# Two transformer layers on 512 tokens with full, linear and sparse attention

A Trainium2 kernel in raw Bass, and a series of changes to it. Each change is traced through the code, then its result is given.

`SP` streams weight items into four `raw` slots; most are then split into a high and a low F32R part, and `PE` forms most projections from three products per chunk into one of eight PSUM banks. Layer 0 runs latent attention over head pairs, and the second layer runs gated linear attention over four heads, sparse attention over top-scored keys, and a mixture over stored key and value rows. `PE`, `SC`, `VE`, `GP` and `SP` each hold a list of operations, and `Engine.do` returns a token of semaphore and count that later operations wait on. `Slots` hands out banks and scratch pieces together with the tokens of their last users. Scratch lives in `L`, whose columns are handed out again at each `phase()`, where the four compute engines wait for each other's counts.

## The inputs

The reference program's inputs, by name, type and shape:

~~~text
x: float32 [1, 512, 1024]
l0_norm: float32 [1024]
l0_w_in: float32 [1024, 1728]
l0_q_norm: float32 [384]
l0_w_uq: float32 [384, 1536]
l0_kv_norm: float32 [256]
l0_w_ukv: float32 [256, 2048]
l0_w_out: float32 [1024, 1024]
l1_norm: float32 [1024]
l1_w_in: float32 [1024, 4096]
l1_conv_w: float32 [3, 3072]
l1_conv_b: float32 [3072]
l1_filt_w1: float32 [33, 64]
l1_filt_b1: float32 [64]
l1_filt_w2: float32 [64, 64]
l1_filt_b2: float32 [64]
l1_filt_w3: float32 [64, 64]
l1_filt_b3: float32 [64]
l1_filt_w4: float32 [64, 4096]
l1_filt_freq: float32 [64]
l1_filt_bias: float32 [2, 1024]
l1_w_out: float32 [1024, 1024]
final_norm: float32 [1024]
c_2: float32 [1, 1024]
w_ada_2: float32 [1, 1024, 6144]
b_ada_2: float32 [1, 6144]
norm1_g_2: float32 [1, 1024]
w_in_2: float32 [1, 1024, 7000]
gla_w_gate_up_2: float32 [1, 16, 512]
gla_b_gate_2: float32 [1, 512]
gla_norm_g_2: float32 [1, 1024]
dsa_kv_norm_g_2: float32 [1, 256]
dsa_w_uk_2: float32 [1, 8, 128, 256]
dsa_w_uv_2: float32 [1, 8, 256, 128]
w_branch_a_2: float32 [1, 1024, 1024]
w_branch_b_2: float32 [1, 1024, 1024]
w_out_2: float32 [1, 1024, 1024]
norm2_g_2: float32 [1, 1024]
peer_w_q_2: float32 [1, 1024, 2048]
peer_sub_keys_1_2: float32 [1, 128, 128]
peer_sub_keys_2_2: float32 [1, 128, 128]
peer_u_2: float32 [1, 16384, 1024]
peer_v_2: float32 [1, 16384, 1024]
final_norm_g_2: float32 [1024]
~~~

## The kernel

This version passes the check below. Parts that the changes do not touch are left out, as marked.

~~~python
from contextlib import ExitStack
from types import CellType, FunctionType
import numpy as np
import concourse.bass as bass
from concourse import mybir
F32 = mybir.dt.float32
F32R = mybir.dt.float32r
U32 = mybir.dt.uint32
ALU = mybir.AluOpType
ACT = mybir.ActivationFunctionType
AXX = mybir.AxisListType.X
P = 128
T = 512
NT = 4
EPS = 1e-6
ITEM = 2048
GLA_H = 4
H = 8
NEG = -1e30
FILL = -1e38
TAKEN = -3e38
AHEAD = 3
CT = 16
VEC = {}
# ... lines 25 to 30 left out
NVEC = _at
CONST = {"ident": (0, 128), "ones": (128, 128), "iota": (256, 128), "rel": (384, 512), "reset": (896, 512)}
NCONST = 1408
def bound(fn):
    cells = tuple(CellType(c.cell_contents) for c in fn.__closure__ or ())
    return FunctionType(fn.__code__, fn.__globals__, fn.__name__, fn.__defaults__, cells)
class Engine:
    def __init__(self, sem):
        self.sem, self.n, self.seen, self.ops, self.open = sem, 0, {}, [], False
    def wait(self, *tokens):
        for tok in tokens:
            if tok is None:
                continue
            sem, value = tok
            if self.seen.get(sem.name, 0) < value:
                self.seen[sem.name] = value
                self.ops.append(lambda e, s=sem, v=value: e.wait_ge(s, v))
    def do(self, fn, *tokens, sig=True):
        self.wait(*tokens)
        fn = bound(fn)
        if sig:
            self.n += 1
            self.ops.append(lambda e, f=fn, s=self.sem: f(e).then_inc(s, 1))
        else:
            self.ops.append(fn)
        self.open = not sig
        return (self.sem, self.n)
    def now(self):
        assert not self.open
        return (self.sem, self.n) if self.n else None
    def run(self, e):
        for op in self.ops:
            op(e)
class Slots:
    def __init__(self, aps):
        self.free = [(ap, ()) for ap in aps]
    def take(self):
        return self.free.pop(0)
    def give(self, ap, *tokens):
        self.free.append((ap, tokens))
def build(nc, ins, out):
    ctx = ExitStack()
    with ctx:
        def sb(name, n, dt=F32):
            return ctx.enter_context(nc.sbuf_tensor(name, [P, n], dt))
        def sem(name):
            return ctx.enter_context(nc.semaphore(name))
        PE, SC, VE, GP, SP = (Engine(sem(n)) for n in ("s_pe", "s_act", "s_dve", "s_pool", "s_sp"))
        raw = sb("raw", 4 * ITEM)
        whl = sb("whl", 4 * ITEM, F32R)
        xhl = sb("xhl", 8192, F32R)
        yhl = sb("yhl", 8192, F32R)
        XT = sb("XT", 4096)
        cst = sb("cst", NCONST)
        vec = sb("vec", NVEC)
        ada = sb("ada", 48)
        mod = sb("mod", 16)
        sc8 = sb("sc8", 8)
        skT = sb("skT", 256)
        LN = 14400
        L = sb("L", LN)
        banks = Slots([ctx.enter_context(nc.psum_tensor(f"bank{i}", [P, 512], F32))[:, :] for i in range(8)])
        def C(name):
            o, n = CONST[name]
            return cst[:, o:o + n]
        def V(name, j):
            o, _ = VEC[name]
            return vec[:, o + j:o + j + 1]
        def F(ap):
            return ap.bitcast(F32)
        ident, ones, iota = C("ident"), C("ones"), C("iota")
        class Local:
            def __init__(self):
                self.at = 0
            def __call__(self, n):
                ap = L[:, self.at:self.at + n]
                self.at += n
                assert self.at <= LN, self.at
                return ap
        def phase():
            toks = [e.now() for e in (PE, SC, VE, GP)]
            for e in (PE, SC, VE, GP):
                e.wait(*toks)
            return Local()
        s_tap = sem("s_tap")
        taps = [0]
        def tap(name, ap):
            if "tap" not in ins:
                return
            toks = [e.now() for e in (PE, SC, VE, GP)]
            d = nc.dram_tensor("tap_" + name, list(ap.shape), F32, kind="ExternalOutput").ap()
            ins["tap"].append("tap_" + name)
            SP.wait(*toks)
            SP.ops.append(lambda e: e.dma_start(d, ap).then_inc(s_tap, 16))
            taps[0] += 16
            for e in (PE, SC, VE, GP, SP):
                e.wait((s_tap, taps[0]))
        s_in = [sem(f"s_in{i}") for i in range(6)]
        def load(i, dst, src, *tokens):
            SP.wait(*tokens)
            SP.ops.append(lambda e: e.dma_start(dst, src).then_inc(s_in[i], 16))
        load(0, XT[:, :].rearrange("p (k t) -> p k t", k=8), ins["xT"].rearrange("(k p) t -> p k t", p=P))
        load(1, cst[:, 0:384], ins["consts"][:, 0:384])
        load(2, vec[:, :], ins["vecs"])
        tk_x, tk_c, tk_v = (s_in[0], 16), (s_in[1], 16), (s_in[2], 16)
        items = []
        for i in range(8):
            items.append(("l0_in", ins["l0_in"][i], ITEM, True))
        for i in range(4):
            items.append(("uq", ins["l0_uq"][i], 1536, True))
            items.append(("ukv", ins["l0_ukv"][i], 1024, True))
            for j in range(6):
                items.append(("ada", ins["w_ada"][6 * i + j], ITEM, False))
        for i in range(4):
            items.append(("l0_out", ins["l0_out"][i], ITEM, True))
        items.append(("small", ins["w_small"], ITEM, True))
        for h in range(GLA_H):
            for j in range(3):
                items.append(("gla", ins["w_gla"][3 * h + j], ITEM, True))
        for i in range(4):
            items.append(("za", ins["w_za"][i], ITEM, True))
            items.append(("ba", ins["w_ba"][i], ITEM, True))
        items.append(("dkv", ins["w_dkv"][0], ITEM, True))
        for i in range(2):
            items.append(("iq", ins["w_iq"][i], ITEM, True))
        for i in range(4):
            if i % 2 == 0:
                items.append(("ukuv", ins["w_ukuv"][i // 2], ITEM, False))
            items.append(("dq", ins["w_dq"][i], ITEM, True))
        for i in range(4):
            items.append(("zb", ins["w_zb"][i], ITEM, True))
            items.append(("bb", ins["w_bb"][i], ITEM, True))
        for i in range(4):
            items.append(("w_out", ins["w_out"][i], ITEM, True))
        for i in range(8):
            items.append(("pq", ins["w_pq"][i], ITEM, True))
        NG = 32
        for g in range(AHEAD):
            items += [("U", ins["U"][2 * g + j], ITEM, True) for j in range(2)]
        for g in range(NG):
            items += [("V", ins["V"][2 * g + j], ITEM, True) for j in range(2)]
# ... lines 172 to 177 left out
        def pump():
            while state["dma"] < len(items) and raw_free[state["dma"] % 4] is not None:
                i = state["dma"]
                r = i % 4
                name, src, n, _ = items[i]
                SP.wait(*raw_free[r])
                raw_free[r] = None
                SP.ops.append(lambda e, r=r, n=n, src=src: e.dma_start(
                    raw[:, r * ITEM:r * ITEM + n], src).then_inc(s_raw[r], 16))
                landed[i] = (s_raw[r], 16 * (i // 4 + 1))
                state["dma"] += 1
# ... lines 189 to 221 left out
        def take(name):
            i = state["use"]
            assert items[i][0] == name, (items[i][0], name)
            while state["conv"] <= min(i + 1, len(items) - 1):
                before = state["conv"]
                convert()
                if state["conv"] == before:
                    break
            assert i in ready
            state["use"] += 1
            return (i,) + ready.pop(i)
        def done(item, *tokens):
            i, _, _, _, where = item
            if items[i][3]:
                whl_free[where] = tokens
            else:
                raw_free[where] = tokens
                pump()
        pump()
        def mm(bank, lhsT, rhs, start, stop, *tokens, sig=False):
            return PE.do(lambda e: e.matmul(bank, lhsT, rhs, start=start, stop=stop, skip_group_check=True),
                         *tokens, sig=sig)
        def mm3(o, a, b, nk, *tokens):
            PE.wait(*tokens)
            for k in range(nk):
                (ah, al), (bh, bl) = a(k), b(k)
                mm(o, ah, bh, k == 0, False)
                mm(o, ah, bl, False, False)
                tok = mm(o, al, bh, False, k == nk - 1, sig=k == nk - 1)
            return tok
        def split(hi, lo, src, tok, *waits):
            th = SC.do(lambda e: e.activation(hi, src, ACT.Copy), tok, *waits)
            tl = VE.do(lambda e: e.tensor_tensor(lo, src, F(hi), ALU.subtract), tok, th, *waits)
            return th, tl
        def hl(base, n):
            def at(k, a=0, b=T):
                return base[:, k * T + a:k * T + b], base[:, n + k * T + a:n + k * T + b]
            return at
        X = hl(xhl, 4096)
        Y = hl(yhl, 4096)
        def wchunk(item, nk, width, c):
            _, hi, lo, _, _ = item
            def at(k):
                o = k * width + c * P
                return hi[:, o:o + P], lo[:, o:o + P]
            return at
        def bank():
            return banks.take()
        def projT(item, c, src, nk=8, width=256, *tokens):
            b, free = bank()
            tok = mm3(b, wchunk(item, nk, width, c), lambda k: src(k), nk, *item[3], *free, *tokens)
            return b, tok
        def rstd(sq_src, nk, width, r, sq, *tokens):
            b, free = bank()
            PE.wait(*free)
            sqs = Slots([sq[:, 0:T], sq[:, T:2 * T]])
            for k in range(nk):
                s, fr = sqs.take()
                src = sq_src(k)
                t = SC.do(lambda e, s=s, src=src: e.activation(s, src, ACT.Square), *tokens, *fr)
                tp = mm(b, ones, s, k == 0, k == nk - 1, t, tk_c, sig=True)
                sqs.give(s, tp)
            t0 = VE.do(lambda e: e.tensor_scalar(r, b, 1.0 / width, EPS, ALU.mult, ALU.add), tp, *tokens)
            banks.give(b, t0)
            t = SC.do(lambda e: e.activation(r, r, ACT.Sqrt), t0)
            return VE.do(lambda e: e.reciprocal(r, r), t)
        loc = Local()
        cq, ckv, kpe, gate = loc(1536), loc(1024), loc(512), loc(4096)
        rt, tmp = loc(T), loc(1024)
        rope = cst[:, 384:1408]
        load(3, rope, ins["rope"])
        tk_r = (s_in[3], 16)
        cosT, sinT = rope[:, 0:T], rope[:, T:2 * T]
        def x_at(k):
            return XT[:, k * T:(k + 1) * T]
        def norm_into(dst, src, nk, r, tr, gain, tmps, *tokens):
            toks = []
            tm = Slots([tmps[:, 0:T], tmps[:, T:2 * T]])
            for k in range(nk):
                t_, fr = tm.take()
                hi, lo = dst(k)
                a = VE.do(lambda e, k=k, t_=t_: e.scalar_tensor_tensor(t_, src(k), gain(k), r, ALU.mult, ALU.mult),
                          tr, tk_v, *fr, *tokens)
                th, tl = split(hi, lo, t_, a)
                tm.give(t_, th, tl)
                toks = [th, tl]
            return toks
        tr = rstd(x_at, 8, 1024, rt, tmp, tk_x)
        tX = norm_into(X, x_at, 8, rt, tr, lambda k: V("l0_norm", k), tmp, tr)
        it = None
        t_l = None
        for ch in range(15):
# ... lines 314 to 318 left out
            if ch < 5:
                dst = cq[:, ch * T:(ch + 1) * T] if ch < 3 else ckv[:, (ch - 3) * T:(ch - 2) * T]
                t = SC.do(lambda e, d=dst, b=b: e.activation(d, b, ACT.Copy), tok)
                banks.give(b, t)
                t_l = t
            elif ch == 5:
                t_k = VE.do(lambda e, b=b: e.tensor_tensor(kpe, b, cosT, ALU.mult), tok, tk_r)
                banks.give(b, t_k)
            elif ch == 6:
                t2 = VE.do(lambda e, b=b: e.tensor_tensor(tmp[:, 0:T], b, sinT, ALU.mult), tok, tk_r, *tX)
                banks.give(b, t2)
                t_k = VE.do(lambda e: e.tensor_tensor(kpe, kpe, tmp[:, 0:T], ALU.add), t2, t_k)
            else:
                g = gate[:, (ch - 7) * T:(ch - 6) * T]
                t = SC.do(lambda e, g=g, b=b: e.activation(g, b, ACT.Silu), tok)
                banks.give(b, t)
        last_pe = tok
        CQ = hl(xhl, 2560)
        CK = lambda k, a=0, b_=T: CQ(k + 3, a, b_)
        tr = rstd(lambda k: cq[:, k * T:(k + 1) * T], 3, 384, rt, tmp, t_l, t_k)
        t1 = norm_into(CQ, lambda k: cq[:, k * T:(k + 1) * T], 3, rt, tr, lambda k: V("l0_q_norm", k), tmp, tr, last_pe)
        tr = rstd(lambda k: ckv[:, k * T:(k + 1) * T], 2, 256, rt, tmp, *t1)
        t2 = norm_into(CK, lambda k: ckv[:, k * T:(k + 1) * T], 2, rt, tr, lambda k: V("l0_kv_norm", k), tmp, tr)
        silc = sc8[:, 0:8]
        o_, n_ = VEC["c_2"]
        t_c = SC.do(lambda e: e.activation(silc, vec[:, o_:o_ + 8], ACT.Silu), tk_v)
        adab, free = bank()
        PE.wait(*free)
        class Attn:
            def __init__(self, loc, causal, scale):
                self.causal, self.scale = causal, scale
                self.P = [Slots([loc((qt + 1) * P if causal else T)]) for qt in range(NT)]
                self.PT = Slots([loc(4 * T)])
                self.st = Slots([loc(4) for _ in range(8)])
            def scores(self, parts, bias=None, *tokens):
                rows = []
                for qt in range(NT):
                    n = (qt + 1) * P if self.causal else T
                    b, free = bank()
                    PE.wait(*free, *tokens)
                    for j, (q, k) in enumerate(parts):
                        ts = mm(b[:, 0:n], q(qt * P, (qt + 1) * P), k(n), j == 0, j == len(parts) - 1,
                                sig=j == len(parts) - 1)
                    p, pf = self.P[qt].take()
                    st, sf = self.st.take()
                    pn = p[:, 0:n]
                    if bias is None:
                        tm = VE.do(lambda e, b=b, st=st: e.tensor_reduce(st[:, 0:1], b, AXX, ALU.max, negate=True),
                                   ts, *sf)
                        tm = VE.do(lambda e, st=st: e.tensor_scalar(st[:, 1:2], st[:, 0:1], self.scale, None,
                                                                    ALU.mult), tm)
                        te = SC.do(lambda e, pn=pn, b=b, st=st: e.activation(
                            pn, b, ACT.Exp, bias=st[:, 1:2], scale=self.scale, accum_out=st[:, 2:3]), tm, *pf)
                        banks.give(b, te)
                    else:
                        bb, tb, bfree = bias(qt)
                        t0 = VE.do(lambda e, pn=pn, b=b, bb=bb, n=n: e.scalar_tensor_tensor(
                            pn, b[:, 0:n], self.scale, bb, ALU.mult, ALU.add), ts, tb, *pf)
                        banks.give(b, t0)
                        bfree(t0)
                        tm = VE.do(lambda e, pn=pn, st=st: e.tensor_reduce(st[:, 1:2], pn, AXX, ALU.max,
                                                                           negate=True), t0, *sf)
                        te = SC.do(lambda e, pn=pn, st=st: e.activation(
                            pn, pn, ACT.Exp, bias=st[:, 1:2], scale=1.0, accum_out=st[:, 2:3]), tm)
                    ti = VE.do(lambda e, st=st: e.reciprocal(st[:, 3:4], st[:, 2:3]), te)
                    tn = VE.do(lambda e, pn=pn, st=st: e.tensor_scalar(pn, pn, st[:, 3:4], None, ALU.mult), ti)
                    self.st.give(st, tn)
                    rows.append((p, tn))
                return rows
            def values(self, rows, v, *tokens):
                pt, ptf = self.PT.take()
                ptv = pt.rearrange("p (c q) -> p c q", c=4)
# ... lines 391 to 409 left out
                o, free = bank()
                PE.wait(*free, *toks, *tokens)
                for c in range(4):
                    a = c * P if self.causal else 0
# ... lines 414 to 427 left out
        def evac(dst, b, tok, *waits, eng=None):
            if eng is VE:
                t = VE.do(lambda e: e.tensor_copy(dst, b), tok, *waits)
            else:
                t = SC.do(lambda e: e.activation(dst, b, ACT.Copy), tok, *waits)
            banks.give(b if b.shape[1] == 512 else b, t)
            return t
        pend = []
        def finish_l0(job):
            rows, vh, hd, tv, rel = job
            o, to = attn.values(rows, vh, tv)
            og = tmpo[:, (hd % 2) * T:(hd % 2 + 1) * T]
            t = VE.do(lambda e: e.tensor_tensor(og, o, gate_keep[:, hd * T:(hd + 1) * T], ALU.mult), to,
                      *ogfree[hd % 2])
            banks.give(o, t)
            hi, lo = Y(hd)
            th, tl = split(hi, lo, og, t)
            ogfree[hd % 2] = (th, tl)
            if rel:
                rel(to)
            return th, tl
        tmpo = L[:, 7680:8704]
        ogfree = [(), ()]
        for pr in range(4):
# ... lines 452 to 468 left out
            for c in range(2):
                b, tok = projT(it, c, CK, 2, 512, *t2)
                tkk = evac(kb[:, c * T:(c + 1) * T], b, tok, *kf)
            vb, vf = vv.take()
            for tt2 in range(2):
                b, free = bank()
                PE.wait(*free)
                _, hi, lo, _, _ = it
                for half in range(2):
                    qt = 2 * tt2 + half
                    first = half == 0
                    for k in range(2):
# ... lines 481 to 485 left out
                        tok = mm(o, a[1], w[0], False, k == 1 and half == 1, sig=k == 1 and half == 1)
                tv = evac(vb[:, tt2 * 512:(tt2 + 1) * 512], b, tok, *vf, eng=VE)
            done(it, tok)
            for j in range(2):
                hd = 2 * pr + j
                o64 = 64 * j
                rows = attn.scores(
                    [(lambda a, b, j=j: qb[:, j * T + a:j * T + b], lambda n, j=j: kb[:, j * T:j * T + n]),
                     (lambda a, b, o=o64: pb[o:o + 64, a:b], lambda n, o=o64: kpe_keep[o:o + 64, 0:n])],
                    None, tq, tp, tkk)
                for q_ in range(3):
                    ia = take("ada")
                    i0 = 6 * pr + 3 * j + q_
                    src = ia[1]
                    for c in range(2):
                        for k in range(8):
                            ta_ = mm(adab[:, 2 * i0 + c:2 * i0 + c + 1], src[:, k * 256 + c * P:k * 256 + (c + 1) * P],
                                     silc[:, k:k + 1], i0 == 0 and c == 0 and k == 0, False, *ia[3], t_c,
                                     sig=k == 7)
                    done(ia, ta_)
                rel = None
                tO = finish_l0((rows, lambda c, j=j, vb=vb: vb[:, c * 256 + j * P:c * 256 + (j + 1) * P], hd, tv, rel))
            e_pe = PE.now()
            qn.give(qb, e_pe)
            kn.give(kb, e_pe)
            qp.give(pb, e_pe)
            vv.give(vb, e_pe)
        o_, n_ = VEC["b_ada_2"]
        t_ada = VE.do(lambda e: e.tensor_tensor(ada[:, :], adab[:, 0:48], vec[:, o_:o_ + 48], ALU.add), ta_, tk_v)
        banks.give(adab, t_ada)
        def AD(part, k):
            return ada[:, part * 8 + k:part * 8 + k + 1]
        for i in range(4):
            it = take("l0_out")
            for c in range(2):
                b, tok = projT(it, c, Y, 8, 256, *tO)
                m = 2 * i + c
                t_x = VE.do(lambda e, b=b, m=m: e.tensor_tensor(x_at(m), x_at(m), b, ALU.add), tok)
                banks.give(b, t_x)
            done(it, tok)
        tap("x1", XT[:, :])
        load(1, cst[:, 384:NCONST], ins["consts"][:, 384:NCONST], VE.now())
        tk_c2 = (s_in[1], 32)
        loc = phase()
        rt, tmp = loc(T), loc(1024)
        tr = rstd(x_at, 8, 1024, rt, tmp, t_x)
        tk = None
        for k in range(8):
            tk = VE.do(lambda e, k=k: e.scalar_tensor_tensor(x_at(k), x_at(k), V("final_norm", k), rt,
                                                             ALU.mult, ALU.mult), tr)
        def modulated(scale_part, shift_part, gname, tk, tmp, rt):
            g0, _ = VEC[gname]
            t_m = VE.do(lambda e: e.scalar_tensor_tensor(mod[:, 0:8], ada[:, scale_part * 8:scale_part * 8 + 8], 1.0,
                                                         vec[:, g0:g0 + 8], ALU.add, ALU.mult), t_ada, SC.now())
            tr = rstd(x_at, 8, 1024, rt, tmp, tk)
            tm = Slots([tmp[:, 0:T], tmp[:, T:2 * T]])
            for k in range(8):
                t_, fr = tm.take()
                hi, lo = X(k)
                a = VE.do(lambda e, k=k, t_=t_: e.tensor_tensor(t_, x_at(k), rt, ALU.mult), tr, *fr)
                a = SC.do(lambda e, k=k, t_=t_: e.activation(t_, t_, ACT.Identity, bias=AD(shift_part, k),
                                                             scale=mod[:, k:k + 1]), a, t_m)
                th, tl = split(hi, lo, t_, a)
                tm.give(t_, th, tl)
            return th, tl
        tX = modulated(1, 0, "norm1_g_2", tk, tmp, rt)
        loc = Local()
        YM = loc(4096)
# ... lines 554 to 582 left out
        AT = loc(T)
        Sst = Slots([loc(256), loc(256)])
        ATv = AT.rearrange("p (t q) -> p t q", t=4)
        t_z = GP.do(lambda e: e.memset(AT, 0.0))
        t_hd = None
        tY = ()
        for h in range(GLA_H):
# ... lines 590 to 610 left out
                tv.append(evac(vtok[:, t2_ * 512:(t2_ + 1) * 512], b, tok, t_hd))
            done(it, tok)
            bg = V("gla_b_gate_2", h)
            t2 = VE.do(lambda e: e.tensor_scalar(E2, bz, bg, None, ALU.add), tz, t_hd)
            banks.give(bz, t2)
            t1 = SC.do(lambda e: e.activation(E1, E2, ACT.Abs), t2, t_hd)
            t1 = SC.do(lambda e: e.activation(E1, E1, ACT.Exp, scale=-1.0), t1)
            t1 = SC.do(lambda e: e.activation(E1, E1, ACT.Ln, bias=1.0), t1)
            t3 = VE.do(lambda e: e.scalar_tensor_tensor(E2, E2, 0.0, E1, ALU.min, ALU.subtract), t1, t2)
            t3 = VE.do(lambda e: e.tensor_tensor_scan(la, C("reset"), E2, 0.0, ALU.mult, ALU.add), t3, tk_c2)
            la_v = la.rearrange("p (c i) -> p c i", c=8)
            E3v = E3.rearrange("p (c i) -> p c i", c=8)
            t4 = VE.do(lambda e: e.tensor_tensor(E3v, la_v[:, :, 63:64].broadcast_to([P, 8, 64]), la_v, ALU.subtract), t3)
            t5 = SC.do(lambda e: e.activation(E1, la, ACT.Exp, scale=1.0 / 16), t3)
            t6 = SC.do(lambda e: e.activation(E2, la, ACT.Exp, scale=-1.0 / 16), t3)
            t7 = SC.do(lambda e: e.activation(E3, E3, ACT.Exp, scale=1.0 / 16), t4)
            t8 = VE.do(lambda e: e.scalar_tensor_tensor(kd, bq, 128.0 ** -0.5, E1, ALU.mult, ALU.mult), tq, t5)
            banks.give(bq, t8)
            t9 = VE.do(lambda e: e.tensor_tensor(E2, bk, E2, ALU.mult), tk_, t6)
            t10 = VE.do(lambda e: e.tensor_tensor(E3, bk, E3, ALU.mult), tk_, t7)
            banks.give(bk, t9, t10)
# ... lines 632 to 639 left out
            for c in range(4):
                tt = mm(b[:, c * P:(c + 1) * P], E2[:, c * P:(c + 1) * P], kd[:, c * P:(c + 1) * P], c == 0, False,
                        t8, t9, sig=c == 3)
            bv = b.rearrange("p (t q) -> p t q", t=4)
            ta = SC.do(lambda e, bv=bv: e.activation(ATv[0:64, :, 0:64], bv[0:64, :, 0:64], ACT.Copy), tt, t_z)
            ta = SC.do(lambda e, bv=bv: e.activation(ATv[64:128, :, 64:128], bv[64:128, :, 64:128], ACT.Copy), tt)
            banks.give(b, ta)
            tg = GP.do(lambda e: e.affine_select(out=ATv, in_=ATv, compare_op=ALU.is_ge, fill=0.0, base=0,
                                                 pattern=[[0, 4], [1, 128]], channel_multiplier=-1), ta)
            ob = [bank(), bank()]
# ... lines 650 to 654 left out
            S = None
            for c in range(8):
# ... lines 657 to 675 left out
                S = (ns, tS)
            rr = la
            tr = rstd(lambda k: ob[k][0], 2, 256, rr, vtok, tO_)
            it = take("gla")
            for vh in range(2):
# ... lines 681 to 683 left out
                banks.give(b, t_s)
                t_n = VE.do(lambda e, vh=vh, ch=ch: e.scalar_tensor_tensor(E2, ob[vh][0], V("gla_norm_g_2", ch), rr,
                                                                           ALU.mult, ALU.mult), tr, t_hd)
                banks.give(ob[vh][0], t_n)
                t_n = VE.do(lambda e: e.tensor_tensor(E2, E2, ke, ALU.mult), t_n, t_s)
                hi, lo = Y(ch)
                th, tl = split(hi, lo, E2, t_n)
                t_hd = tl
                SC.wait(tl)
                tY = (th, tl)
            done(it, tok)
        for i in range(4):
            it = take("za")
            sg = []
            for c in range(2):
                b, tok = projT(it, c, X, 8, 256)
                dst = (E1, E2)[c]
                t = SC.do(lambda e, b=b, d=dst: e.activation(d, b, ACT.Sigmoid), tok, VE.now())
                banks.give(b, t)
                sg.append(t)
            done(it, tok)
            it = take("ba")
            for c in range(2):
                b, tok = projT(it, c, Y, 8, 256, *tY)
                m = 2 * i + c
                t = VE.do(lambda e, b=b, m=m, d=(E1, E2)[c]: e.tensor_tensor(YM[:, m * T:(m + 1) * T], b, d, ALU.mult),
                          tok, sg[c])
                banks.give(b, t)
            done(it, tok)
        tap("ya", YM)
        loc = phase()
        loc.at = keep
        ck, rt2, tmp2 = loc(1024), loc(T), loc(1024)
        it = take("dkv")
        for c in range(2):
            b, tok = projT(it, c, X, 8, 256)
            t = evac(ck[:, c * T:(c + 1) * T], b, tok)
        done(it, tok)
        tr = rstd(lambda k: ck[:, k * T:(k + 1) * T], 2, 256, rt2, tmp2, t)
        for k in range(2):
            t_ck = VE.do(lambda e, k=k: e.scalar_tensor_tensor(ck[:, k * T:(k + 1) * T], ck[:, k * T:(k + 1) * T],
                                                               V("dsa_kv_norm_g_2", k), rt2, ALU.mult, ALU.mult), tr)
        loc.at = keep + 1024
        Mb = loc(1280)
        mo = [0, P, 3 * P, 6 * P]
        keep2 = loc.at
        iq = loc(4 * T)
        work = loc(T)
        rl = Slots([loc(T), loc(T)])
        m8 = loc(8)
        for i in range(2):
            it = take("iq")
            for c in range(2):
                b, tok = projT(it, c, X, 8, 256)
                t_iq = evac(iq[:, (2 * i + c) * T:(2 * i + c + 1) * T], b, tok, t_ck)
            done(it, tok)
        t_mb = GP.do(lambda e: e.memset(Mb[:, 0:P], 0.0), t_ck)
        t_mb = GP.do(lambda e: e.affine_select(out=Mb[:, 0:P], in_=Mb[:, 0:P], compare_op=ALU.is_ge, fill=NEG, base=0,
                                               pattern=[[-1, P]], channel_multiplier=1), t_mb)
        tMb = [t_mb]
        for qt in range(1, NT):
            n = (qt + 1) * P
            acc = Mb[:, mo[qt]:mo[qt] + n]
            ta = None
            for hh in range(8):
                o64 = 64 * (hh % 2)
# ... lines 750 to 760 left out
                else:
                    ta = VE.do(lambda e, r_=r_, acc=acc, w=w, n=n: e.scalar_tensor_tensor(
                        acc, r_[:, 0:n], w, acc, ALU.mult, ALU.add), t, ta)
                rl.give(r_, ta)
            ta = GP.do(lambda e, acc=acc, n=n: e.affine_select(
                out=acc[:, n - P:n], in_=acc[:, n - P:n], compare_op=ALU.is_ge, fill=FILL, base=0,
                pattern=[[-1, P]], channel_multiplier=1), ta)
            for r in range(16):
                tm = VE.do(lambda e, acc=acc: e.max(m8, acc), ta)
                ta = VE.do(lambda e, acc=acc: e.match_replace(acc, m8, acc, TAKEN), tm)
            ta = VE.do(lambda e, acc=acc: e.tensor_scalar(acc, acc, TAKEN, NEG, ALU.not_equal, ALU.mult), ta)
            tMb.append(ta)
        tap("mb", Mb)
        tap("ada", ada[:, :])
        phase()
        loc.at = keep2
        attn = Attn(loc, True, 128.0 ** -0.5)
        qd = Slots([loc(1024)])
        kv = Slots([loc(1024), loc(1024)])
        bia = Slots([glow])
        rel = C("rel")
        for i in range(4):
            if i % 2 == 0:
# ... lines 784 to 790 left out
            for c in range(2):
                hd = 2 * i + c
                u0 = (hd % 4) * 512
                kvb, kvf = kv.take()
                b, free = bank()
                for k in range(2):
                    tok = mm(b, uk[1][:, u0 + k * 256:u0 + k * 256 + P], ck[:, k * T:(k + 1) * T], k == 0, k == 1,
                             *uk[3], *free, t_ck, sig=k == 1)
                tk1 = evac(kvb[:, 0:T], b, tok, *kvf)
                b, free = bank()
# ... lines 801 to 804 left out
                                 uk[1][:, u0 + k * 256 + P:u0 + k * 256 + 2 * P], s_ == 0 and k == 0, False,
                                 sig=s_ == 3 and k == 1)
                tk2 = evac(kvb[:, T:2 * T], b, tok, *kvf)
                slope = float(2.0 ** -(hd + 1))
                def bias(qt, slope=slope):
                    n = (qt + 1) * P
                    bb, bf = bia.take()
                    t = VE.do(lambda e: e.scalar_tensor_tensor(bb[:, 0:n], rel[:, 384 - P * qt:512], -slope,
                                                               Mb[:, mo[qt]:mo[qt] + n], ALU.mult, ALU.add),
                              tMb[qt], tk_c2, *bf)
                    return bb[:, 0:n], t, lambda tok: bia.give(bb, tok)
                rows = attn.scores([(lambda a, b_, c=c: q[:, c * T + a:c * T + b_], lambda n, kvb=kvb: kvb[:, 0:n])],
                                   bias, tq, tk1)
                o, to = attn.values(rows, lambda s_, kvb=kvb: kvb[:, T + s_ * P:T + (s_ + 1) * P], tk2)
                kv.give(kvb, to)
                hi, lo = Y(hd)
                th, tl = split(hi, lo, o, to)
                banks.give(o, th, tl)
            qd.give(q, to)
# ... lines 824 to 827 left out
        loc.at = keep
        E1, E2, E3 = loc(T), loc(T), loc(T)
        for i in range(4):
            it = take("zb")
            sg = []
            for c in range(2):
                b, tok = projT(it, c, X, 8, 256)
                t = SC.do(lambda e, b=b, d=(E1, E2)[c]: e.activation(d, b, ACT.Sigmoid), tok, VE.now())
                banks.give(b, t)
                sg.append(t)
            done(it, tok)
            it = take("bb")
            for c in range(2):
                b, tok = projT(it, c, Y, 8, 256, *tY)
                m = 2 * i + c
                d = (E1, E2)[c]
                t = VE.do(lambda e, b=b, d=d: e.tensor_tensor(d, b, d, ALU.mult), tok, sg[c])
                banks.give(b, t)
                t = VE.do(lambda e, m=m, d=d: e.tensor_tensor(YM[:, m * T:(m + 1) * T], YM[:, m * T:(m + 1) * T], d,
                                                              ALU.add), t)
            done(it, tok)
        for m in range(8):
            hi, lo = X(m)
            tM = split(hi, lo, YM[:, m * T:(m + 1) * T], t, PE.now())
        for i in range(4):
            it = take("w_out")
            for c in range(2):
                b, tok = projT(it, c, X, 8, 256, *tM)
                m = 2 * i + c
                t_x = VE.do(lambda e, b=b, m=m: e.scalar_tensor_tensor(x_at(m), b, AD(2, m), x_at(m),
                                                                       ALU.mult, ALU.add), tok)
                banks.give(b, t_x)
            done(it, tok)
        tap("x2", XT[:, :])
        loc = phase()
        rt, tmp = loc(T), loc(1024)
        tX = modulated(4, 3, "norm2_g_2", t_x, tmp, rt)
        load(5, skT[:, :], ins["skT"])
        tk_sk = (s_in[5], 16)
        loc = Local()
        iaT, ibT, gT = loc(T), loc(T), loc(T)
        keep = loc.at
        qh = Slots([loc(1024)])
# ... lines 871 to 919 left out
        for qt in range(NT):
# ... lines 921 to 940 left out
            for s_, ix in ((0, hi16), (1, lo16)):
                f = VE.do(lambda e, ix=ix: e.tensor_copy(fi, ix.bitcast(U32)), a1, a2, t_prev)
                bgv = big.rearrange("p (h k j) -> p h k j", h=8, k=16)
                o = VE.do(lambda e: e.tensor_tensor(
                    big.rearrange("p (m j) -> p m j", j=16), fi.unsqueeze(2).broadcast_to([P, 128, 16]),
                    iota[:, 0:16].unsqueeze(1).broadcast_to([P, 128, 16]), ALU.is_equal), f, tk_c)
                o = VE.do(lambda e, s_=s_, qt=qt, bgv=bgv: e.tensor_tensor(
                    bgv, bgv, i16fv[:, s_, qt, :, :].unsqueeze(2).broadcast_to([P, 8, 16, 16]), ALU.mult), o, ti)
                o = VE.do(lambda e: e.tensor_reduce(fg, big.rearrange("p (m j) -> p m j", j=16), AXX, ALU.add), o,
                          t_prev)
                b, free = bank()
                tt = PE.do(lambda e, b=b: e.transpose(b[:, 0:P], fg, ident), o, *free)
                dst = (iaT, ibT)[s_][:, qt * P:(qt + 1) * P]
                t_prev = SC.do(lambda e, b=b, dst=dst: e.activation(dst, b[:, 0:P], ACT.Copy), tt)
                banks.give(b, t_prev)
# ... lines 956 to 961 left out
            fv = fi.rearrange("p (h k) -> p h k", h=8)
            a = VE.do(lambda e: e.tensor_reduce(tot[:, 0:8], fv, AXX, ALU.add), a)
            a = VE.do(lambda e: e.reciprocal(tot[:, 8:16], tot[:, 0:8]), a)
            a = VE.do(lambda e: e.tensor_tensor(fg.rearrange("p (h k) -> p h k", h=8), fv,
                                                tot[:, 8:16].unsqueeze(2).broadcast_to([P, 8, 16]), ALU.mult), a)
            b, free = bank()
            tt = PE.do(lambda e, b=b: e.transpose(b[:, 0:P], fg, ident), a, *free)
            dst = gT[:, qt * P:(qt + 1) * P]
            t_prev = SC.do(lambda e, b=b, dst=dst: e.activation(dst, b[:, 0:P], ACT.Copy), tt)
            banks.give(b, t_prev)
        t_idx = t_prev
        tap("ia", iaT)
        tap("ib", ibT)
        tap("g", gT)
        tap("h2h", xhl[:, 0:4096].bitcast(F32))
        loc = phase()
        loc.at = keep
        AB = Slots([loc(2048) for _ in range(AHEAD)])
        def hidden(g):
            ab, af = AB.take()
            for j in range(2):
                it = take("U")
                for bb in range(2):
                    b, free = bank()
# ... lines 986 to 999 left out
        gd = nc.dram_tensor("gates", (T // CT, P, P * CT), F32).ap()
        stages = Slots([loc(P * CT), loc(P * CT)])
        stage_sem = [sem("s_gw0"), sem("s_gw1")]
        ohA = Slots([loc(P) for _ in range(4)])
        ohB = Slots([loc(P) for _ in range(4)])
        for ch in range(T // CT):
# ... lines 1006 to 1024 left out
            SC.wait(te)
            SC.ops.append(lambda e, st=st, ch=ch: e.dma_start(gd[ch], st).then_inc(stage_sem[ch % 2], 16))
            stages.give(st, (stage_sem[ch % 2], 16 * (ch // 2 + 1)))
        written = [(s, 16 * (T // CT // 2)) for s in stage_sem]
# ... lines 1029 to 1033 left out
        def fetch(g):
            (buf, i), gf = gring.take()
            gn[i] += 16
            SP.wait(*written, *gf)
            SP.ops.append(lambda e, buf=buf, i=i, g=g: e.dma_start(
                buf.rearrange("p (c x) -> p c x", c=T // CT), gdv[g]).then_inc(s_gr[i], 16))
            return buf, i, (s_gr[i], gn[i])
        AG = Slots([yhl[:, 0:4096], yhl[:, 4096:8192]])
# ... lines 1042 to 1092 left out
        for qt in range(NT):
            for half in range(2):
# ... lines 1095 to 1100 left out
                t = evac(yo[:, qt * 1024 + half * 512:qt * 1024 + (half + 1) * 512], b, tt, eng=VE if half else None)
                SP.wait(t)
            SP.ops.append(lambda e, qt=qt: e.dma_start(out[0, qt * P:(qt + 1) * P, :],
                                                       yo[:, qt * 1024:(qt + 1) * 1024]).then_inc(s_out, 16))
        SP.ops.append(lambda e: e.wait_ge(s_out, 64))
        assert state["use"] == len(items)
        block = ctx.enter_context(nc.Block())
        @block.sync
        def _(e):
            SP.run(e)
        @block.scalar
        def _(e):
            SC.run(e)
        @block.vector
        def _(e):
            VE.run(e)
        @block.gpsimd
        def _(e):
            GP.run(e)
        @block.tensor
        def _(e):
            PE.run(e)
_INS = ["xT", "consts", "vecs", "rope", "gate_up", "skT", "l0_in", "l0_uq", "l0_ukv", "l0_out", "w_ada", "w_small",
# ... lines 1124 to 1126 left out
    def cols(w, chunks):
        w = np.concatenate([w[:, c] for c in chunks], axis=1)
        n = w.shape[1] // 256
        return w.reshape(8, P, n, 256).transpose(2, 1, 0, 3).reshape(n, P, 2048)
    def sl(a0, n):
        return [slice(a0 + i * P, a0 + (i + 1) * P) for i in range(n // P)]
# ... lines 1133 to 1188 left out
def kernel(**inputs):
    import concourse.bacc as bacc
    from concourse.bass_utils import run_bass_kernel_spmd as run
    nc = bacc.Bacc("TRN2", target_bir_lowering=False, num_devices=1)
    arrays = layouts(inputs)
    args = {k: nc.dram_tensor("in_" + k, v.shape, F32, kind="ExternalInput").ap() for k, v in arrays.items()}
    out = nc.dram_tensor("out_0", (1, T, 1024), F32, kind="ExternalOutput").ap()
    build(nc, args, out)
    r = run(nc, [{"in_" + k: v for k, v in arrays.items()}], core_ids=[0])
    return r.results[0]["out_0"]
~~~

## The check

Each version is built for the chip and then run in the instruction-level simulator with its race detector on. The run must end, and the outputs must be finite and agree with the reference within bounds. A version can fail by a data race (a PSUM bank conflict among them), a semaphore race, a deadlock, NaN or inf, wrong values, a read of memory that it has not written, or a refusal by the build. The simulator fills memory that was never written with NaN and refuses most reads of bytes that still belong to an earlier tile.

## Change 1, to the kernel above

~~~diff
--- before.py
+++ after.py
@@ -112,19 +112,6 @@
             for e in (PE, SC, VE, GP):
                 e.wait(*toks)
             return Local()
-        s_tap = sem("s_tap")
-        taps = [0]
-        def tap(name, ap):
-            if "tap" not in ins:
-                return
-            toks = [e.now() for e in (PE, SC, VE, GP)]
-            d = nc.dram_tensor("tap_" + name, list(ap.shape), F32, kind="ExternalOutput").ap()
-            ins["tap"].append("tap_" + name)
-            SP.wait(*toks)
-            SP.ops.append(lambda e: e.dma_start(d, ap).then_inc(s_tap, 16))
-            taps[0] += 16
-            for e in (PE, SC, VE, GP, SP):
-                e.wait((s_tap, taps[0]))
         s_in = [sem(f"s_in{i}") for i in range(6)]
         def load(i, dst, src, *tokens):
             SP.wait(*tokens)
@@ -523,7 +510,6 @@
                 t_x = VE.do(lambda e, b=b, m=m: e.tensor_tensor(x_at(m), x_at(m), b, ALU.add), tok)
                 banks.give(b, t_x)
             done(it, tok)
-        tap("x1", XT[:, :])
         load(1, cst[:, 384:NCONST], ins["consts"][:, 384:NCONST], VE.now())
         tk_c2 = (s_in[1], 32)
         loc = phase()
@@ -710,7 +696,6 @@
                           tok, sg[c])
                 banks.give(b, t)
             done(it, tok)
-        tap("ya", YM)
         loc = phase()
         loc.at = keep
         ck, rt2, tmp2 = loc(1024), loc(T), loc(1024)
@@ -770,8 +755,6 @@
                 ta = VE.do(lambda e, acc=acc: e.match_replace(acc, m8, acc, TAKEN), tm)
             ta = VE.do(lambda e, acc=acc: e.tensor_scalar(acc, acc, TAKEN, NEG, ALU.not_equal, ALU.mult), ta)
             tMb.append(ta)
-        tap("mb", Mb)
-        tap("ada", ada[:, :])
         phase()
         loc.at = keep2
         attn = Attn(loc, True, 128.0 ** -0.5)
@@ -811,7 +794,7 @@
                     bb, bf = bia.take()
                     t = VE.do(lambda e: e.scalar_tensor_tensor(bb[:, 0:n], rel[:, 384 - P * qt:512], -slope,
                                                                Mb[:, mo[qt]:mo[qt] + n], ALU.mult, ALU.add),
-                              tMb[qt], tk_c2, *bf)
+                              tMb[qt], tk_c, *bf)
                     return bb[:, 0:n], t, lambda tok: bia.give(bb, tok)
                 rows = attn.scores([(lambda a, b_, c=c: q[:, c * T + a:c * T + b_], lambda n, kvb=kvb: kvb[:, 0:n])],
                                    bias, tq, tk1)
@@ -858,7 +841,6 @@
                                                                        ALU.mult, ALU.add), tok)
                 banks.give(b, t_x)
             done(it, tok)
-        tap("x2", XT[:, :])
         loc = phase()
         rt, tmp = loc(T), loc(1024)
         tX = modulated(4, 3, "norm2_g_2", t_x, tmp, rt)
@@ -970,10 +952,6 @@
             t_prev = SC.do(lambda e, b=b, dst=dst: e.activation(dst, b[:, 0:P], ACT.Copy), tt)
             banks.give(b, t_prev)
         t_idx = t_prev
-        tap("ia", iaT)
-        tap("ib", ibT)
-        tap("g", gT)
-        tap("h2h", xhl[:, 0:4096].bitcast(F32))
         loc = phase()
         loc.at = keep
         AB = Slots([loc(2048) for _ in range(AHEAD)])
~~~

The change deletes the `tap` helper, its semaphore `s_tap` and every call to it, and makes the `VE` instruction in `bias` wait on `tk_c` instead of `tk_c2`. Two things are to be checked: whether `VE` has already waited for `s_in[1]` to reach 32 before `bias` reads `rel`, and whether no engine relied on a wait that the `tap` calls emitted.

`C("rel")` is columns 384 to 895 of `cst` and `C("reset")` columns 896 to 1407, and the second `load(1, ...)` fills both. `s_in[1]` gets 16 from each of the two loads, so it reaches 32 only when both have landed in full. The `tensor_tensor_scan` of the first head still takes `tk_c2`, which puts a wait for 32 on `VE` and stores 32 in `seen`. `bias` is called after the head loop, so its instruction stands behind that wait in `VE`'s list. With `tk_c`, `Engine.wait` compares 32 with 16 and adds nothing, as it did with `tk_c2`.

`tap` returns at once unless `"tap"` is in `ins`. `kernel` fills `args` with DRAM access patterns only, while `tap` needs `ins["tap"]` to be a list it can append to, so no call got past its first test. No wait came from `tap`, and `s_tap` was never incremented. The orders at those points stay: `load(1, ...)` still passes `VE.now()`, and `phase()` still makes `PE`, `SC`, `VE` and `GP` wait on each other.

Verdict: it passes the check.

Result: the version passed the check.

## Change 2, to the kernel above

~~~diff
--- before.py
+++ after.py
@@ -130,7 +130,7 @@
             SP.wait(*tokens)
             SP.ops.append(lambda e: e.dma_start(dst, src).then_inc(s_in[i], 16))
         load(0, XT[:, :].rearrange("p (k t) -> p k t", k=8), ins["xT"].rearrange("(k p) t -> p k t", p=P))
-        load(1, cst[:, 0:384], ins["consts"][:, 0:384])
+        load(1, cst[:, :], ins["consts"])
         load(2, vec[:, :], ins["vecs"])
         tk_x, tk_c, tk_v = (s_in[0], 16), (s_in[1], 16), (s_in[2], 16)
         items = []
~~~

The change makes the first `load(1, ...)` fill all of `cst` rather than columns 0 to 383, leaving `rope` and the later reload as they were. Two things are to be checked: whether the writes of `load(1, ...)` and `load(3, ...)` to `cst[:, 384:1408]` are ordered, and whether `tk_r` guarantees that `cosT` and `sinT` hold `rope` data when `VE` reads them.

`load` begins with `SP.wait(*tokens)`, and neither `load(1, cst[:, :], ins["consts"])` nor `load(3, rope, ins["rope"])` passes a token, so neither adds a wait. The first now writes columns 0 to 1407 of `cst`, and `rope` is `cst[:, 384:1408]`, so both write the same 1024 columns. Both transfers go out on the queue of `SP`. The Trainium skill, on its page "DMA: Bandwidth & Descriptors", states that a later descriptor of one queue may finish its write before an earlier one, and that only a wait on the first transfer's semaphore orders two DMAs. The two writes are unordered.

`VE` reads `cosT` and `sinT` at `ch == 5` and `ch == 6` behind `tok` and `tk_r`. `tk_r` is `(s_in[3], 16)` and counts the `rope` transfer. `tok` follows the `ones` matmuls of `rstd`, which waited on `tk_c`, so both transfers have landed by then. Neither token says which landed last, and the columns can hold constants in place of `rope` data. The overlapping writes to `cst` are a data race.

Verdict: it fails with a data race.

Result: the version failed with a data race.

~~~text
RaceCondition: Single-core race (core 0)
WRITE(cst) without proper synchronization with prior op WRITE(cst) that updates s_in1 to 16, but this WRITE only waited on s_in1 >= 0. Both are SDMA packets (numbered per (queue, engine) ring, over the whole run, in the order their producers registered them): prior is packets on HWDGE queue of SP (qSPDynamicHW) engines 0,1,2,3,4,5,6,7,8,9,10,11,12,13,14,15 (#1 on engine 0); current is packets on HWDGE queue of SP (qSPDynamicHW) engines 0,1,2,3,4,5,6,7,8,9,10,11,12,13,14,15 (#7 on engine 0): same ring (engine 0), but no packet from #1 up to (not including) #7 carries DMB or WB, and a bit on the [cut]
[cut]
~~~

## Change 3, to the kernel above

This one passes the check and is taken as given; later changes start from it.

~~~diff
--- before.py
+++ after.py
@@ -617,7 +617,7 @@
             t1 = SC.do(lambda e: e.activation(E1, E1, ACT.Exp, scale=-1.0), t1)
             t1 = SC.do(lambda e: e.activation(E1, E1, ACT.Ln, bias=1.0), t1)
             t3 = VE.do(lambda e: e.scalar_tensor_tensor(E2, E2, 0.0, E1, ALU.min, ALU.subtract), t1, t2)
-            t3 = VE.do(lambda e: e.tensor_tensor_scan(la, C("reset"), E2, 0.0, ALU.mult, ALU.add), t3, tk_c2)
+            t3 = VE.do(lambda e: e.tensor_tensor_scan(la, C("reset"), E2, 0.0, ALU.mult, ALU.add), t3, tk_c)
             la_v = la.rearrange("p (c i) -> p c i", c=8)
             E3v = E3.rearrange("p (c i) -> p c i", c=8)
             t4 = VE.do(lambda e: e.tensor_tensor(E3v, la_v[:, :, 63:64].broadcast_to([P, 8, 64]), la_v, ALU.subtract), t3)
@@ -811,7 +811,7 @@
                     bb, bf = bia.take()
                     t = VE.do(lambda e: e.scalar_tensor_tensor(bb[:, 0:n], rel[:, 384 - P * qt:512], -slope,
                                                                Mb[:, mo[qt]:mo[qt] + n], ALU.mult, ALU.add),
-                              tMb[qt], tk_c2, *bf)
+                              tMb[qt], tk_c, *bf)
                     return bb[:, 0:n], t, lambda tok: bia.give(bb, tok)
                 rows = attn.scores([(lambda a, b_, c=c: q[:, c * T + a:c * T + b_], lambda n, kvb=kvb: kvb[:, 0:n])],
                                    bias, tq, tk1)
~~~

## Change 4, on top of change 3

~~~diff
--- before.py
+++ after.py
@@ -288,7 +288,7 @@
         loc = Local()
         cq, ckv, kpe, gate = loc(1536), loc(1024), loc(512), loc(4096)
         rt, tmp = loc(T), loc(1024)
-        rope = cst[:, 384:1408]
+        rope = loc(1024)
         load(3, rope, ins["rope"])
         tk_r = (s_in[3], 16)
         cosT, sinT = rope[:, 0:T], rope[:, T:2 * T]
@@ -524,8 +524,6 @@
                 banks.give(b, t_x)
             done(it, tok)
         tap("x1", XT[:, :])
-        load(1, cst[:, 384:NCONST], ins["consts"][:, 384:NCONST], VE.now())
-        tk_c2 = (s_in[1], 32)
         loc = phase()
         rt, tmp = loc(T), loc(1024)
         tr = rstd(x_at, 8, 1024, rt, tmp, t_x)
~~~

The change allocates `rope` in `L` instead of `cst[:, 384:1408]` and removes the second `load(1, ...)` together with `tk_c2`. Two things are to be checked: whether `cst[:, 384:NCONST]` is filled with the constants before `reset` and `rel` are read, and whether the columns of `L` given to `rope` stay free of other writes until `cosT` and `sinT` are last read.

`load(1, cst[:, 0:384], ins["consts"][:, 0:384])` writes columns 0 to 383 of `cst`. In the version it starts from, columns 384 to 1407 were written twice, by `load(3, rope, ...)` and by the second `load(1, ...)`. The diff sends the first of these to `L` and removes the other. `C("reset")` is columns 896 to 1407 and `C("rel")` columns 384 to 895, so neither is covered by the remaining load. The scan waits on `tk_c`, which is `(s_in[1], 16)`; the first load alone satisfies it, so `VE` is not stopped. In the first head of the linear attention, `tensor_tensor_scan(la, C("reset"), E2, ...)` reads 512 columns of `cst` that were never written. `bias` has the same fault with `rel`, but comes after the head loop.

In `L`, the earlier pieces take 1536, 1024, 512, 4096, 512 and 1024 columns, so `rope` is columns 8704 to 9727, below `LN` at 14400. `tmpo` ends at 8704, where `rope` begins. Whatever these columns hold later, the scan's operand lies in `cst`, and its read of unwritten memory breaks the check.

Verdict: it reads memory that it has not written, or goes out of bounds.

Result: the version read memory that it had not written, or went out of bounds.

~~~text
RuntimeError: Attempt to read data for sbuf tensor cst (id: 11) accessed memory that's uninitialized
~~~
